# A change to a kernel

A Trainium2 kernel in raw Bass. Each change is traced through the code before it is run; then its result is given, and at the end why.

## The inputs

From the reference program:

~~~python
D_MODEL = 1024
BATCH = 1
SEQ = 128
DEPTH = 1
DEC_BATCH = 1
DEC_SEQ = 512
PAST_LEN = 256
GRID_W = 64
H_Q = 8
H_KV = 2
HD = 128
ROPE_F = HD // 4
ROPE_THETA = 10000.0
Q_BLOCK = 128
D_INNER = 2 * D_MODEL
SSD_P = 64
H_SSD = D_INNER // SSD_P
SSD_G = 8
SSD_N = 128
CONV_K = 5
CHUNK = 128
D_FF = 4 * D_MODEL
ALPHA = (2.0 * DEPTH) ** 0.25
BETA = (8.0 * DEPTH) ** -0.25
EPS = 1e-6
Q_DIM = H_Q * HD
KV_DIM = H_KV * HD
BC_DIM = SSD_G * SSD_N
XBC_DIM = D_INNER + 2 * BC_DIM
DT_DIM = 2 * H_SSD
GATE_DIM = 2 * D_MODEL
IN_DIM = Q_DIM + 2 * KV_DIM + D_INNER + XBC_DIM + DT_DIM + GATE_DIM
SPLIT_IDX = [Q_DIM, Q_DIM + KV_DIM, Q_DIM + 2 * KV_DIM, Q_DIM + 2 * KV_DIM + D_INNER,
             Q_DIM + 2 * KV_DIM + D_INNER + XBC_DIM, Q_DIM + 2 * KV_DIM + D_INNER + XBC_DIM + DT_DIM]
kernel_name = "hybrid_gqa_ssd_diffusion_prefix_step"
~~~

The reference program's inputs, by name, type and shape:

~~~text
x_prompt: float32 [1, 128, 1024]
x_sample: float32 [1, 512, 1024]
cache_k: float32 [1, 1, 256, 2, 128]
cache_v: float32 [1, 1, 256, 2, 128]
state_ssd: float32 [1, 1, 2, 32, 64, 128]
c: float32 [1, 1024]
c_ctx: float32 [1024]
w_mod: float32 [1, 1024, 6144]
b_mod: float32 [1, 6144]
w_in: float32 [1, 1024, 9792]
q_norm: float32 [1, 128]
k_norm: float32 [1, 128]
conv_w: float32 [1, 5, 4096]
conv_b: float32 [1, 4096]
a_log: float32 [1, 2, 32]
dt_bias: float32 [1, 2, 32]
d_skip: float32 [1, 32]
ssd_norm: float32 [1, 2048]
w_attn_o: float32 [1, 1024, 1024]
w_ssd_o: float32 [1, 2048, 1024]
w_out: float32 [1, 1024, 1024]
ln1_g: float32 [1, 1024]
ln1_b: float32 [1, 1024]
w_mlp1: float32 [1, 1024, 4096]
b_mlp1: float32 [1, 4096]
w_mlp2: float32 [1, 4096, 1024]
b_mlp2: float32 [1, 1024]
ln2_g: float32 [1, 1024]
ln2_b: float32 [1, 1024]
~~~

## The kernel

This version passes the check below. Parts that the changes do not touch are left out, as marked.

~~~python
import math
from contextlib import ExitStack, contextmanager
import concourse.bass as bass
from concourse import mybir
F32 = mybir.dt.float32
F32R = mybir.dt.float32r
ACT = mybir.ActivationFunctionType
ALU = mybir.AluOpType
AX = mybir.AxisListType
P = 128
D = 1024
KT = D // P
CTX, LAT, PAST = 128, 512, 256
NT = (CTX + LAT) // P
HQ, HKV, HD = 8, 2, 128
DI = 2 * D
NH, SP_ = 32, 64
NG, NS = 8, 128
R = NH // NG
BC = NG * NS
# ... lines 21 to 26 left out
C_Z = HQ * HD + 2 * HKV * HD
# ... lines 28 to 30 left out
TP = CTX + 2 + LAT + 2
HALF = TP // 2
NCONV = CTX + 2 + LAT
BW = 256
# ... lines 35 to 41 left out
def count(sem, step=1, start=0):
    return {"sem": sem, "step": step, "base": start, "k": 0, "round": None, "per": 0}
def value(c, back=0):
    v = c["step"] * (c["base"] + c["k"] - back)
    assert v > 0, "a wait stands where there is something to wait for"
    return v if c["round"] is None else c["round"] * (c["per"] * c["step"]) + v
def step(c, n=1):
    c["k"] += n
    return c["step"]
def due(c, back=0):
    step(c)
    return value(c, back)
# ... lines 54 to 69 left out
def build(nc, a, outs):
    y_p, y_s, out_k, out_v, out_st = outs
    scratch = lambda n, shape: nc.dram_tensor(n, shape, F32, kind="Internal").ap()
    xs_d = scratch("xs_nat", (NT, P, DI))
    bn_d = scratch("b_nat", (NT, P, BC))
    bct_d = scratch("bc_t", (NT, P, 2 * NG, P))
    qkt_d = scratch("qk_t", (HQ + HKV, P, NT * P))
    kct_d = scratch("cached_k_t", (P, HKV * PAST))
    v_d = scratch("v_nat", (NT, P, HKV * HD))
    acs_d = scratch("decay_sums_t", (2, NT, NH, P))
    y_d = scratch("y_nat", (NT, P, DI))
    z_d = scratch("z_nat", (NT, P, DI))
    g_d = scratch("gates_t", (2 * KT, P, TP))
    hb_d = scratch("h_back", (NT, P, DI))
    m1_d = scratch("attention_branch", (KT, P, TP))
    gr_d = scratch("gate_rows", (2, KT, 2, P))
    with ExitStack() as ctx:
        def sb(n, shape, dt=F32):
            return ctx.enter_context(nc.sbuf_tensor(n, shape, dt))
        def sem(n):
            return ctx.enter_context(nc.semaphore(n))
# ... lines 91 to 100 left out
        dts = sb("dts", [P, NT, 2 * NH])
        dta = sb("dta", [P, NT, 2 * NH])
        dec = sb("dec", [P, NT, 3, 2 * NH])
        sdt = dec[:, :, 1]
# ... lines 105 to 108 left out
        dsk = sb("dsk", [P, NH])
# ... lines 110 to 112 left out
        AR = (nc.sbuf_top - A0) // 4
        arena = nc.alloc_sbuf_tensor_at("arena", [P, AR], F32, offset=A0)
# ... lines 115 to 136 left out
        c1 = Carve()
# ... lines 138 to 142 left out
        cq = Carve()
# ... lines 144 to 146 left out
        c2 = Carve(c1.at)
# ... lines 148 to 156 left out
        dtu = c2(3, NT, 2 * NH)
        mrow = t5.rearrange("p t n -> p (t n)")[0:4, 0:2 * BW]
        c2.at = -(-c2.at // 8) * 8
# ... lines 160 to 166 left out
        kct = c2(HKV * PAST)
        dtt = c2(TP)[0:2 * NH]
        acst = c2(NT * P)[0:2 * NH]
        c5 = Carve()
# ... lines 171 to 196 stand in the diff
        kcT = c4(HKV, PAST)
        pr = c4(2, LAT + PAST)
        sm = c4(2, 16)
# ... lines 200 to 207 stand in the diff
        yl = nc.alloc_sbuf_tensor_at("yl", [P, 2 * KT, TP], F32R, offset=A0 + 4 * YW)
        c6 = Carve(2 * YW)
        yst = c6(DI)
        gat = c6(2, TP)
# ... lines 212 to 229 left out
        acc = ctx.enter_context(nc.psum_tensor("acc", [P, 4, 512], F32))
        tp = ctx.enter_context(nc.psum_tensor("tp", [P, 4, 512], F32))
        modp = tp[:, 2, 0:8 * KT].rearrange("p (b c) -> p b c", c=4)
        names = """rows_in rows_turned silu_ok x_in xn_ok hi_of_h h_ok modc_ok mod_used mod_hi_done mod_lo_done
# ... lines 234 to 243 stand in the diff
            back_ok xwb_ok mod_copied pad_ok var_ok dev_ok y_out yc_out yc_in yt_in yt_ok y_turned y_hi y_ok
            gm_in gb_ok merge_sum
            merge_hi merge_ok gate_turned gate_copied gate_out rows2_in x1_ok h2_hi h2_ok relu_ok square_ok
            ff_ok final_ok out_done norm_in g1_in hb_first_out""".split() + [f"mod_in{r}" for r in range(KT)]
        s = {n: ctx.enter_context(nc.semaphore(n)) for n in names}
        OPEN = ("nat_out", "conv_out", "zst_out", "gst_out", "qts_out")
        pair = lambda n: [count(s[n + b], 16, 1 if n in OPEN else 0) for b in "01"]
        W = lambda ap: ap.rearrange("(k p) n -> p k n", p=P)
        w_mod, w_in = W(a["w_mod"][0]), W(a["w_in"][0])
        w_ao, w_so, w_out = W(a["w_attn_o"][0]), W(a["w_ssd_o"][0]), W(a["w_out"][0])
        w_1, w_2 = W(a["w_mlp1"][0]), W(a["w_mlp2"][0])
        block = ctx.enter_context(nc.Block())
# ... lines 256 to 276 left out
        def block_done(p):
            if p < N_ZP:
                return p // NT if p % NT == NT - 1 else None
            return DI // BW + (p - N_ZP) // 4 if (p - N_ZP) % 4 == 3 else None
# ... lines 281 to 283 left out
        def _(sp):
# ... lines 285 to 299 left out
                sp.dma_start(raw[:, slot], src).then_inc(raws[slot]["sem"], step(raws[slot]))
# ... lines 301 to 310 left out
                sp.dma_start(mraw[:, b], w_mod[:, :, (8 + b) * BW:(9 + b) * BW]).then_inc(mraws[b]["sem"], step(mraws[b]))
# ... lines 312 to 320 left out
                        sp.wait_ge(lo["sem"], value(lo, 2))
# ... lines 322 to 324 left out
                    sp.wait_ge(mlo["sem"], value(mlo, 2))
                    sp.dma_start(mraw[:, b], w_mod[:, :, bass.ds(i * (2 * BW) + (10 + b) * BW, BW)]).then_inc(mraws[b]["sem"], step(mraws[b]))
# ... lines 327 to 331 left out
                            sp.wait_ge(lo["sem"], value(lo, 2))
                        load(b, src[:, :, bass.ds(i * (2 * BW) + (col + b * BW), BW)])
            def block(src, col, b):
                step(lo)
                sp.wait_ge(lo["sem"], value(lo, 2))
                load(b % 2, src[:, :, col + b * BW:col + (b + 1) * BW])
# ... lines 338 to 340 left out
            sp.dma_start(nrow[:, 1], a["k_norm"][0].partition_broadcast(P)).then_inc(s["norm_in"], 16)
# ... lines 342 to 345 left out
            sp.dma_start(kcr, hk(a["cache_k"])).then_inc(s["kcr_in"], 16)
            for c in pair("nat_out"):
                step(c, 2 * (RX + RB))
                sp.wait_ge(c["sem"], value(c))
            for c in pair("conv_out"):
# ... lines 351 to 383 stand in the diff
                for p in range(pieces["k"], pieces["k"] + n):
                    b = block_done(p)
                    if b is None:
                        continue
                    if b + 4 < DI // BW:
                        block(w_in, C_Z, b + 4)
                    elif b + 4 < DI // BW + 2 * D // BW:
                        block(w_in, C_G, b + 4 - DI // BW)
                    elif b + 4 < DI // BW + 2 * D // BW + 4:
# ... lines 393 to 425 stand in the diff
                weights(F_LAT[c - 1])
# ... lines 427 to 461 stand in the diff
            sp.wait_ge(s["yc_out"], 16)
            step(yo, 4)
            sp.wait_ge(yo["sem"], value(yo))
            sp.dma_start(flat(yy), y_d[0]).then_inc(s["yc_in"], 16)
            weights(F_END)
            sp.wait_ge(s["att_ok"], HQ + HKV)
# ... lines 468 to 471 left out
                sp.wait_ge(c["sem"], value(c))
            def gate_in(k):
                sp.dma_start(gat[:, k % 2], g_d[k]).then_inc(gat_in[k % 2]["sem"], step(gat_in[k % 2]))
# ... lines 475 to 493 left out
                    sp.wait_ge(lo["sem"], value(lo, 2))
# ... lines 495 to 497 left out
                sp.wait_ge(c["sem"], value(c))
# ... lines 499 to 506 left out
                        sp.wait_ge(lo["sem"], value(lo, 2))
# ... lines 508 to 519 left out
                    sp.wait_ge(lo["sem"], value(lo, 2))
# ... lines 521 to 525 left out
                        sp.wait_ge(lo["sem"], value(lo, 2))
# ... lines 527 to 530 left out
                        sp.wait_ge(lo["sem"], value(lo, 2))
# ... lines 532 to 535 left out
                        sp.wait_ge(lo["sem"], value(lo, 2))
# ... lines 537 to 543 left out
                    sp.wait_ge(lo["sem"], value(lo, 2))
# ... lines 545 to 548 left out
                    sp.wait_ge(lo["sem"], value(lo, 2))
                load(b % 2, w_2[:, 3 * KT:4 * KT, b * BW:(b + 1) * BW])
            sp.wait_ge(lo["sem"], value(lo, 1))
# ... lines 552 to 559 left out
        def _(po):
# ... lines 561 to 566 left out
                po.wait_ge(turned["sem"], due(turned))
                po.dma_start(dst, nst[:, u]).then_inc(nat_out[u]["sem"], step(nat_out[u]))
            def store_conv(u, g):
                po.wait_ge(silu["sem"], due(silu))
                to = bct_d[:, :, g]
                po.dma_start(to[0], cvs[:, u, 0:P]).then_inc(conv_out[u]["sem"], step(conv_out[u]))
                po.dma_start(to[1:NT].rearrange("c p o t -> p c (o t)"),
                                                cvs[:, u, 2 + P:NCONV].rearrange("p (c t) -> p c t", t=P)).then_inc(conv_out[u]["sem"], step(conv_out[u]))
# ... lines 575 to 588 left out
            flat = lambda t: t.rearrange("p h q -> p (h q)")
            def heads_out(h0):
                for h in (h0, h0 + 1):
                    po.wait_ge(copied["sem"], due(copied))
                    po.dma_start(qkt_d[h], qts[:, h % 2]).then_inc(qo[h % 2]["sem"], step(qo[h % 2]))
# ... lines 594 to 603 left out
            po.wait_ge(free["sem"], value(free))
# ... lines 605 to 610 left out
            po.wait_ge(s["qk_copied"], HQ + 1)
            po.dma_start(kct_d, kct).then_inc(s["kct_out"], 16)
            step(copied)
            heads_out(8)
            zo, go = pair("zst_out"), pair("gst_out")
            pieces = count(s["acc_ready"])
            def stores(n):
# ... lines 618 to 628 stand in the diff
                        po.dma_start(g_d[u], gst[:, u % 2]).then_inc(go[u % 2]["sem"], step(go[u % 2]))
                step(pieces, n)
            def barred(n):
                b = n % 2
                po.wait_ge(s[f"abc_in{b}"], 16 * (n // 2 + 1))
                po.tensor_tensor(abc[:, b], abc[:, b], bars.rearrange("p (d t) -> p d t", d=2).unsqueeze(2).broadcast_to([P, 2, R, P]),
                                 ALU.add).then_inc(s["abc_ok"], 1)
# ... lines 636 to 673 left out
                po.wait_ge(free["sem"], due(free))
                po.dma_start(m1_d[n], ast[:, n % 2]).then_inc(ao[n % 2]["sem"], step(ao[n % 2]))
            for c in ao:
                po.wait_ge(c["sem"], value(c))
# ... lines 678 to 685 left out
        def _(pe):
# ... lines 687 to 690 left out
            def mul(out, l, r, first=True, last=True):
                return pe.matmul(out, l, r, start=first, stop=last)
# ... lines 693 to 711 left out
                pe.wait_ge(mlo["sem"], due(mlo))
                mod_block(whi[:, r % 2], wlo[:, r % 2], acc[0:4, r // 2, r % 2 * BW:(r % 2 + 1) * BW]).then_inc(mod_used["sem"], step(mod_used))
# ... lines 714 to 720 left out
                        pe.wait_ge(free["sem"], value(free, 2))
# ... lines 722 to 725 left out
                    last.then_inc(ready["sem"], step(ready))
# ... lines 727 to 738 left out
                    pe.wait_ge(free["sem"], value(free, 2))
                t_pass(slot, sub, u, mh, ml).then_inc(ready["sem"], step(ready))
# ... lines 741 to 745 left out
                        pe.wait_ge(free["sem"], value(free, 2))
# ... lines 747 to 750 left out
                    last.then_inc(ready["sem"], step(ready))
            def turn_tile(n):
                pe.wait_ge(silu["sem"], due(silu))
                step(tfree)
                if some(tfree, 1):
                    pe.wait_ge(tfree["sem"], value(tfree, 1))
# ... lines 757 to 759 left out
                last.then_inc(turned["sem"], step(turned))
# ... lines 761 to 763 left out
                        pe.wait_ge(lo["sem"], due(lo))
# ... lines 765 to 768 left out
                    pe.wait_ge(mlo["sem"], due(mlo))
                    mod_block(mwh[:, b], mwl[:, b], tp[0:4, 2, b * BW:(b + 1) * BW]).then_inc(mod_used["sem"], step(mod_used))
                if turning:
                    turn_tile(3)
                pe.wait_ge(mrows["sem"], due(mrows))
                step(mcopied)
                pe.wait_ge(mcopied["sem"], value(mcopied, 1))
                out = tp[:, 3, 0:16].rearrange("p (b c) -> p b c", c=4)
                mod_columns(out, mrow, 4).then_inc(mcols["sem"], step(mcols))
# ... lines 778 to 787 left out
            pe.wait_ge(mcopied["sem"], value(mcopied))
            pe.wait_ge(tfree["sem"], value(tfree))
# ... lines 790 to 799 left out
                        pe.wait_ge(lo["sem"], due(lo))
                        n_block(b, mh, ml)
            def qkv_block(n):
                pe.wait_ge(lo["sem"], due(lo))
# ... lines 804 to 809 left out
                    pe.wait_ge(tfree["sem"], value(tfree, 2))
# ... lines 811 to 814 left out
                    last.then_inc(turned["sem"], step(turned))
# ... lines 816 to 842 left out
            pe.wait_ge(tfree["sem"], value(tfree))
# ... lines 844 to 852 left out
            last.then_inc(turned["sem"], step(turned))
# ... lines 854 to 858 left out
                    pe.wait_ge(lo["sem"], due(lo))
                step(free)
                pe.wait_ge(free["sem"], value(free, 2))
# ... lines 862 to 865 left out
                last.then_inc(ready["sem"], step(ready))
            def gate_half(n):
                unit, part = n // 2, n % 2
                slot, sub = unit // 2 % 2, unit % 2
                if n % 4 == 0:
                    pe.wait_ge(lo["sem"], due(lo))
                if part == 0:
                    step(free)
                    pe.wait_ge(free["sem"], value(free, 1))
# ... lines 875 to 881 left out
                    last.then_inc(ready["sem"], step(ready))
            def fill(n):
                for p in range(pieces["k"], pieces["k"] + n):
                    if p < N_ZP:
                        z_tile(p)
# ... lines 887 to 904 stand in the diff
                else:
                    if some(stc):
                        pe.wait_ge(stc["sem"], value(stc))
                    step(stc, 2)
                for k in (0, 1):
                    w = slice(k * R * SP_, (k + 1) * R * SP_)
# ... lines 911 to 931 stand in the diff
                    if some(qok, 2):
# ... lines 933 to 951 stand in the diff
            pe.wait_ge(stc["sem"], value(stc))
            h0t, h0c = count(s["h0_turned"]), count(s["h0_ok"])
            for d, buf in enumerate(h0raw):
# ... lines 955 to 958 left out
                        pe.wait_ge(h0c["sem"], value(h0c, 2))
# ... lines 960 to 962 left out
                    last.then_inc(h0t["sem"], step(h0t))
            bst, bfree, xwo = count(s["back_ready"]), count(s["back_ok"]), count(s["xwb_ok"])
            for j in range(1, 4):
# ... lines 966 to 978 stand in the diff
                fill(F_LAT[c - 1])
# ... lines 980 to 991 stand in the diff
            score, prob = count(s["score_ready"]), count(s["prob_ok"])
            expd, pv, pvf = count(s["exp_ok"]), count(s["pv_ready"]), count(s["att_ok"])
            pt_turned, pt_free = count(s["p_turned"]), count(s["p_copied"])
            pe.wait_ge(s["att_in"], 16 * 5)
# ... lines 996 to 1001 left out
                        pe.wait_ge(expd["sem"], value(expd, 2))
# ... lines 1003 to 1009 left out
                        pe.wait_ge(expd["sem"], value(expd, 2))
                    for r in range(R):
                        last = mul(acc[:, 2 * u, r * P:(r + 1) * P], qT[:, R * g + r, LAT:], qT[:, HQ + g, LAT:])
                last.then_inc(score["sem"], step(score))
            def turn_p(n):
                u = n % 2
                pe.wait_ge(prob["sem"], due(prob))
                step(pt_free)
                if some(pt_free, 1):
                    pe.wait_ge(pt_free["sem"], value(pt_free, 1))
                for j in range(6 if n < N_SCORE else R):
                    last = pe.transpose(tp[:, j // 4, (j % 4) * P:(j % 4 + 1) * P], pr[:, u, j * P:(j + 1) * P], ident)
                last.then_inc(pt_turned["sem"], step(pt_turned))
# ... lines 1023 to 1025 left out
                    pe.wait_ge(pvf["sem"], value(pvf, 2))
# ... lines 1027 to 1095 left out
        def _(act):
# ... lines 1097 to 1107 left out
            def out_of_acc(dst, src, func):
                act.wait_ge(ready["sem"], due(ready))
                act.activation(dst, src, func).then_inc(free["sem"], step(free))
# ... lines 1111 to 1226 left out
            act.wait_ge(s["dt_abs"], 1)
            act.activation(dtu[:, 1], dtu[:, 0], ACT.Exp, scale=-1.0).then_inc(steps["sem"], step(steps))
# ... lines 1229 to 1234 stand in the diff
            act.activation(acst[:, 0:4 * P], tp[0:2 * NH, 0], ACT.Copy)
            act.activation(acst[:, 4 * P:], tp[0:2 * NH, 1, NT * 2 * NH:NT * 2 * NH + P], ACT.Copy).then_inc(s["acst_ok"], 1)
            for n in range(2, 5):
                act.wait_ge(s["rot_ok"], n - 1)
# ... lines 1239 to 1243 left out
            act.activation(kct, tp[:, 2], ACT.Copy).then_inc(qc["sem"], step(qc))
            for c in nat_out + conv_out:
                act.wait_ge(c["sem"], value(c))
            zo, go = pair("zst_out"), pair("gst_out")
            pieces = count(s["acc_ready"])
            def weights(n):
# ... lines 1250 to 1260 stand in the diff
                            for z in zo:
                                act.wait_ge(z["sem"], value(z))
# ... lines 1263 to 1268 left out
            e_ok, quad, stc = count(s["e_ok"]), count(s["states_ready"]), count(s["st_copied"])
            zin, tho, sqi, sqo = count(s["z_in"], 16), count(s["th_ok"]), count(s["sq_in"]), count(s["sq_ok"])
            flat = lambda t: t.rearrange("p h q -> p (h q)")
            def exps(n):
                b, c, g = n % 2, n // NG, n % NG
                act.wait_ge(s["abc_ok"], n + 1)
                if n >= 2:
                    act.wait_ge(s["group_ready"], n - 1)
                for d in range(2):
                    for r in range(R):
# ... lines 1279 to 1284 stand in the diff
                    act.activation(flat(buf)[:, q * 512:(q + 1) * 512], bank, ACT.Copy).then_inc(stc["sem"], step(stc))
            def tanhs(q):
# ... lines 1287 to 1289 left out
                if some(tho, 2):
                    act.wait_ge(s["gz_ok"], value(tho, 2))
                act.activation(th[:, q % 2], zc[:, q * 512:(q + 1) * 512], ACT.Tanh, scale=0.5).then_inc(tho["sem"], 1)
            def squares(c, q):
# ... lines 1294 to 1299 stand in the diff
            exps(0)
            weights(1)
# ... lines 1302 to 1305 left out
            act.wait_ge(s["v_out"], 16)
# ... lines 1307 to 1483 left out
        def _(dve):
# ... lines 1485 to 1487 left out
            def do(ins):
                ins.then_inc(dv["sem"], step(dv))
                dve.wait_ge(dv["sem"], value(dv))
# ... lines 1491 to 1560 left out
            def convolve(n, ct):
# ... lines 1562 to 1568 left out
                for t in range(1, TAPS):
                    ins = dve.scalar_tensor_tensor(o, x[:, t:t + NCONV], w(t), o, ALU.mult, ALU.add)
# ... lines 1571 to 1595 left out
            heads = lambda ap: ap.rearrange("p t (h d) -> p (t h) d", d=HD)
# ... lines 1597 to 1604 left out
            def rotated(n):
# ... lines 1606 to 1624 left out
                dve.tensor_tensor(rot[:, n % 2, 1:NT], q[:, 1:NT], t5[:, 1:NT], ALU.add).then_inc(s["rot_ok"], 1)
                dve.wait_ge(s["rot_ok"], n + 1)
            dve.wait_ge(s["dt_turned"], 1)
            do(dve.tensor_tensor(dtu[:, 2], tp[:, 2, 0:NT * 2 * NH].rearrange("p (t h) -> p t h", t=NT), mid(dtb), ALU.add))
            do(dve.tensor_scalar(dtu[:, 0], dtu[:, 2], -1.0, None, ALU.mult))
            dve.tensor_tensor(dtu[:, 0], dtu[:, 0], dtu[:, 2], ALU.max).then_inc(s["dt_abs"], 1)
            do(dve.tensor_scalar(dtu[:, 2], dtu[:, 2], 0.0, None, ALU.max))
# ... lines 1632 to 1637 stand in the diff
            rotated(0)
# ... lines 1639 to 1645 stand in the diff
            for n in range(2, 5):
                squared(n)
# ... lines 1648 to 1660 left out
            dve.wait_ge(s["v_out"], 16)
            dve.wait_ge(s["dsk_in"], 16)
            pieces = count(s["acc_ready"])
            def weights(n):
                for p in range(pieces["k"], pieces["k"] + n):
                    b = block_done(p)
# ... lines 1667 to 1688 stand in the diff
                dve.wait_ge(cbo["sem"], value(cbo))
# ... lines 1690 to 1699 stand in the diff
                    dve.wait_ge(s["y_out"], 16 * (c - 1))
                    dve.wait_ge(s["sq_ok"], 4 * (c - 1))
                dve.tensor_tensor(yy[:, h], v(tp[:, 2]), f4(dec[:, c, 0], q), ALU.mult)
                do(dve.tensor_tensor(tq, v(tp[:, 3]), f4(dec[:, c, 0, NH:], q), ALU.mult))
# ... lines 1704 to 1718 stand in the diff
                h = slice(8 * q, 8 * q + 8)
                dve.tensor_tensor(yy[:, h], before, v(banks(q)[0]), ALU.add).then_inc(qok["sem"], step(qok))
                dve.wait_ge(qok["sem"], value(qok))
            def gated(q):
                w = slice(q * 512, (q + 1) * 512)
                dve.wait_ge(tho["sem"], due(tho))
# ... lines 1725 to 1744 stand in the diff
            back, bok, xwo = count(s["back_ready"]), count(s["back_ok"]), count(s["xwb_ok"])
            backr = count(s["back_ready"])
            dve.wait_ge(s["h0_ok"], 8)
            dve.wait_ge(s["yc_out"], 16)
            for j, c in ((1, 4), (2, 3), (3, 2)):
                def back_scaled(q):
# ... lines 1751 to 1760 stand in the diff
                        back_scaled(q + 1)
                    h = slice(8 * q, 8 * q + 8)
                    do(dve.tensor_tensor(backs[j][:, h], backs[j - 1][:, h], f4(dec[:, c, 2, NH:], q), ALU.mult))
                    dve.wait_ge(backr["sem"], due(backr))
                    ins = dve.tensor_tensor(backs[j][:, h], backs[j][:, h], v(acc[:, 2 + q % 2]), ALU.add)
                    ins.then_inc(bok["sem"], step(bok))
# ... lines 1767 to 1773 stand in the diff
                    weighted(g)
                    weights(F_LAT_G[g])
# ... lines 1776 to 1783 stand in the diff
                combined(3, yy[:, 24:32])
                gated(3)
# ... lines 1786 to 1809 left out
            def att_lower(h):
                dve.wait_ge(ahi["sem"], due(ahi))
                if h < HQ:
                    cols = (slice(h, h + 1), slice(CTX + 2, NCONV))
                    src = tp[:, 2 + h % 2].unsqueeze(1)
                else:
                    cols = (slice(R * (h - HQ), R * (h - HQ) + R), slice(0, CTX))
                    src = tp[:, 2 + h % 2].rearrange("p (r t) -> p r t", r=R)
# ... lines 1818 to 1853 left out
            def y_lower(n):
                t = TILES[n]
                for j in range(4):
                    dve.wait_ge(yhi["sem"], due(yhi))
                    part = (slice(4 * j, 4 * j + 4), slice(tok(t), tok(t) + P))
# ... lines 1859 to 2000 left out
~~~

## The check

Each version is built for the chip and then run in the instruction-level simulator with its race detector on. The run must end, and the outputs must be finite and agree with the reference within bounds. A version can fail by a data race, a semaphore race, a deadlock, NaN or inf, wrong values, a read of memory that it has not written, or a refusal by the build. The simulator fills memory that was never written with NaN and refuses most reads of bytes that still belong to an earlier tile.

## Change 1, to the kernel above

~~~diff
--- before.py
+++ after.py
@@ -171,26 +171,27 @@
         hF = c5(NH, SP_)
         hB = c5(NH, SP_)
         yy = c5(NH, SP_)
-        c5.at = max(c5.at, cq.at)
-        zst = c5(2, NT, BW)
-        gst = zst.rearrange("p a t n -> p (a t n)")[:, 0:2 * TP].rearrange("p (a t) -> p a t", a=2)
+        xwf = c5(2, 8, SP_)
+        assert c5.at >= cq.at
+        gst = c5(2, TP)
+        zst = gst.rearrange("p a t -> p (a t)")[:, 0:NT * BW].rearrange("p (t n) -> p t n", t=NT)
+        assert c5.at <= c1.at
+        zc = c5(DI)
         c5x = c5.at
-        xdf, xdb, xwf = (c5(2, 8, SP_) for _ in range(3))
         ee = c5(2, 2, R, P)
         cb = c5(NG * P)
-        c5.at += NG * P
-        zc = c5(DI)
         tq = c5(8, SP_)
-        c5.at = AR - 7 * DI // 2
-        assert c5.at >= c2.at - NT * P - TP
+        c5.at = AR - 11 * 1024
         abc = c5(2, 2, R, P)
-        bcx = c5(2 * NG, P)
-        bnx = c5(NG, NS)
-        xs = c5(NH, SP_)
+        xs1, bn1, ct1 = c5(NH, SP_), c5(NG, NS), c5(NG, P)
+        assert c5.at >= c2.at
+        h0b = c5.at - NG * P
+        ct0, btx, bn0, xs0 = c5(NG, P), c5(NG, P), c5(NG, NS), c5(NH, SP_)
+        xs, bnx, ctx_t = (xs0, xs1), (bn0, bn1), (ct0, ct1)
         xwb = cst[:, K_COS:K_COS + 8 * P].rearrange("p (s h q) -> p s h q", h=8, q=SP_)
         th = cst[:, K_COS:K_COS + 8 * P].rearrange("p (s n) -> p s n", s=2)
         backs = (hB, yy, zc.rearrange("p (h q) -> p h q", q=SP_), hB)
-        h0raw = (zc, bcx.rearrange("p g t -> p (g t)"))
+        h0raw = (zc, arena[:, h0b:h0b + DI])
         c4 = Carve()
         vn = c4(NT, HKV * HD)
         vc = c4(PAST // P, HKV * HD)
@@ -200,8 +201,8 @@
         assert c4.at <= 4096
         c4.at = c5x
         pT = c4(2, (LAT + PAST) // P, LAT)
-        assert c4.at <= c5x + 3 * 1024 + 2048 + 2048
-        c4.at = AR - 7 * DI // 2
+        assert c4.at <= AR - 6400
+        c4.at = AR - 6400
         qT = c4(HQ + HKV, NT * P)
         YW = 2 * KT * TP
         yh = nc.alloc_sbuf_tensor_at("yh", [P, 2 * KT, TP], F32R, offset=A0)
@@ -234,10 +235,10 @@
             mod_rows mod_cols cond_hi cond_lo raw_in0 raw_in1 mraw_in0 mraw_in1 hi_done lo_done w_half
             acc_ready acc_free dve_step act_step conv_ok conv_silu turned turned_free nat_out0 nat_out1
             conv_out0 conv_out1 dt_in dt_split dt_hi dt_mm dt_copied dt_turned dt_abs dt_soft dt_sums dt_summed
-            dt_exp dt_ok acst_ok acs_out kcr_in kct_out v_out rot_ok
+            dt_exp dt_ok dt_ln acst_ok acs_out kcr_in kct_out v_out rot_ok
             out_kv zst_out0 zst_out1 gst_out0 gst_out1 qts_out0 qts_out1 score_ready max_ok exp_ok prob_ok
             pv_ready att_hi att_ok att_in
-            gat_in0 gat_in1 gat_ok ast_out0 ast_out1 xs_in x_free bn_in bc_in abc_in0 abc_in1 z_in zc_ok sq_in sq_ok
+            gat_in0 gat_in1 gat_ok ast_out0 ast_out1 xs_in0 xs_in1 bn_in0 bn_in1 bt_in ct_in0 ct_in1 abc_in0 abc_in1 z_in zc_ok sq_in sq_ok
             hb_in dsk_in h0_in h0_turned h0_ok th_ok gz_ok
             cb_ready cb_ok bars_ok abc_ok e_ok m_ok xd_ok group_ready states_ready carried_ok quad_ok
             hb_out st_copied st_out kout_ok qk_turned qk_copied p_turned p_copied back_ready
@@ -351,33 +352,26 @@
                 step(c, 2 * 2 * (RB + RC))
                 sp.wait_ge(c["sem"], value(c))
             flat = lambda t: t.rearrange("p h q -> p (h q)")
-            quad, backr, xfree = count(s["states_ready"]), count(s["back_ready"]), count(s["x_free"])
-            n_abc = count(s["abc_in0"])
-            def scan_x(c):
-                sp.dma_start(flat(xs), xs_d[c]).then_inc(s["xs_in"], 16)
-            def scan_b(c):
-                sp.dma_start(flat(bnx), bn_d[c]).then_inc(s["bn_in"], 16)
-            def scan_bc(c):
-                sp.dma_start(flat(bcx), bct_d[c].rearrange("p g t -> p (g t)")).then_inc(s["bc_in"], 16)
-            def decays_in(c, g):
-                n = n_abc["k"]
-                step(n_abc)
-                if n >= 2:
-                    sp.wait_ge(s["e_ok"], n - 1)
-                src = acs_d[:, c, R * g:R * g + R].rearrange("d r t -> d (r t)").partition_broadcast(P)
-                sp.dma_start(abc[:, n % 2].rearrange("p d r t -> p d (r t)"), src).then_inc(s[f"abc_in{n % 2}"], 16)
+            CHUNKS = (0, 4, 3, 2, 1, 2, 3, 4)
+            xsin, bnin, ctin = pair("xs_in"), pair("bn_in"), pair("ct_in")
+            def scan_in(n):
+                c, b = CHUNKS[n], n % 2
+                sp.dma_start(flat(bnx[b]), bn_d[c]).then_inc(bnin[b]["sem"], step(bnin[b]))
+                sp.dma_start(flat(xs[b]), xs_d[c]).then_inc(xsin[b]["sem"], step(xsin[b]))
+            def b_in(c):
+                sp.dma_start(btx, bct_d[c][:, 0:NG]).then_inc(s["bt_in"], 16)
+            def c_in(c, b):
+                sp.dma_start(ctx_t[b], bct_d[c][:, NG:]).then_inc(ctin[b]["sem"], step(ctin[b]))
+            def h_in(c, q):
+                w = slice(q * 512, (q + 1) * 512)
+                sp.dma_start(flat(hB)[:, w], hb_d[c][:, w]).then_inc(s["hb_in"], 16)
             sp.dma_start(dsk[:], a["d_skip"][0].partition_broadcast(P)).then_inc(s["dsk_in"], 16)
-            scan_x(0)
-            scan_b(0)
-            scan_bc(0)
+            scan_in(0)
+            b_in(0)
+            c_in(0, 0)
             for b in range(4, 6):
                 block(w_in, C_Q, b)
-            for b in range(2):
-                block(w_in, C_Z, b)
-            sp.wait_ge(s["acs_out"], 32)
-            decays_in(0, 0)
-            decays_in(0, 1)
-            for b in range(2, 4):
+            for b in range(4):
                 block(w_in, C_Z, b)
             pieces = count(s["acc_ready"])
             def weights(n):
@@ -393,33 +387,27 @@
                         block(w_ao, 0, b + 4 - DI // BW - 2 * D // BW)
                 step(pieces, n)
             weights(F_CTX)
-            sp.wait_ge(s["kct_out"], 16)
+            sp.wait_ge(s["rot_ok"], 5)
             h0 = lambda d: a["state_ssd"][0, 0, d].rearrange("(j h) q n -> (h q) j n", h=2)
             sp.dma_start(h0raw[0].rearrange("p (j n) -> p j n", n=NS), h0(0)).then_inc(s["h0_in"], 16)
+            sp.wait_ge(s["kct_out"], 16)
+            scan_in(1)
             sp.wait_ge(s["cb_ready"], 1)
             sp.dma_start(h0raw[1].rearrange("p (j n) -> p j n", n=NS), h0(1)).then_inc(s["h0_in"], 16)
+            b_in(1)
             for g in range(NG):
                 weights(F_CTX_G[g])
-                if g + 2 < NG:
-                    decays_in(0, g + 2)
-            step(quad, 4)
-            sp.wait_ge(quad["sem"], value(quad))
-            scan_b(NT - 1)
-            sp.wait_ge(xfree["sem"], due(xfree))
-            scan_x(NT - 1)
+            sp.wait_ge(s["quad_ok"], 4)
+            scan_in(2)
             weights(F_H0)
-            for j, c in enumerate((4, 3, 2)):
+            sp.wait_ge(s["h0_turned"], 8)
+            c_in(1, 0)
+            c_in(2, 1)
+            for n in range(3, 6):
                 for q in range(4):
                     weights(F_BACK)
-                step(backr, 4)
-                sp.wait_ge(backr["sem"], value(backr))
-                scan_b(c - 1)
-                scan_x(c - 1)
-                if j == 1:
-                    decays_in(1, 0)
-                    decays_in(1, 1)
-            sp.wait_ge(s["h0_turned"], 8)
-            scan_bc(1)
+                sp.wait_ge(s["back_ready"], 4 * (n - 2))
+                scan_in(n)
             zo = pair("zst_out")
             yo = count(s["y_out"], 16)
             for c in range(1, NT):
@@ -427,35 +415,35 @@
                 if c == 1:
                     sp.wait_ge(s["hb_first_out"], 16)
                     sp.wait_ge(s["hb_out"], 16 * 3)
-                    sp.dma_start(flat(hB), hb_d[c]).then_inc(s["hb_in"], 16)
+                    for q in range(4):
+                        h_in(c, q)
                     for z in zo:
-                        step(z, DI // BW // 2)
+                        step(z, DI // BW)
                         sp.wait_ge(z["sem"], value(z))
                     sp.dma_start(zc, z_d[c]).then_inc(s["z_in"], 16)
+                elif c + 1 < NT:
+                    sp.wait_ge(s["quad_ok"], 4 * c)
+                    scan_in(c + 4)
+                    c_in(c + 1, c % 2)
                 for g in range(NG):
                     weights(F_LAT_G[g])
-                    if g + 2 < NG:
-                        decays_in(c, g + 2)
-                    elif c + 1 < NT:
-                        decays_in(c + 1, g + 2 - NG)
-                step(quad, 4)
-                sp.wait_ge(quad["sem"], value(quad))
-                if c + 1 < NT:
-                    scan_b(c + 1)
-                    scan_bc(c + 1)
-                    sp.dma_start(flat(hB), hb_d[c + 1]).then_inc(s["hb_in"], 16)
-                    sp.wait_ge(xfree["sem"], due(xfree))
-                    scan_x(c + 1)
+                    if c + 1 < NT:
+                        if g == 0:
+                            sp.wait_ge(s["cb_ready"], c + 1)
+                            b_in(c + 1)
+                        if g % 2 == 1:
+                            sp.wait_ge(s["states_ready"], 4 * c + g // 2 + 1)
+                            h_in(c + 1, g // 2)
                 sp.wait_ge(s["sq_ok"], 4 * c)
                 sp.dma_start(zc, z_d[(c + 1) % NT]).then_inc(s["z_in"], 16)
-            sp.wait_ge(s["group_ready"], NT * NG)
+            sp.wait_ge(s["states_ready"], 4 * NT)
             for c in pair("qts_out"):
                 step(c, (HQ + HKV) // 2)
                 sp.wait_ge(c["sem"], value(c))
             sp.wait_ge(s["v_out"], 16)
+            sp.dma_start(qT[:, HQ:], qkt_d.rearrange("h p t -> p h t")[:, HQ:]).then_inc(s["att_in"], 16)
             sp.dma_start(qT[:, 0:HQ], qkt_d.rearrange("h p t -> p h t")[:, 0:HQ]).then_inc(s["att_in"], 16)
-            sp.wait_ge(xfree["sem"], due(xfree))
-            sp.dma_start(qT[:, HQ:], qkt_d.rearrange("h p t -> p h t")[:, HQ:]).then_inc(s["att_in"], 16)
+            sp.wait_ge(s["quad_ok"], 4 * NT)
             sp.dma_start(kcT.rearrange("p h t -> p (h t)"), kct_d).then_inc(s["att_in"], 16)
             sp.dma_start(vn, v_d.rearrange("t p c -> p t c")).then_inc(s["att_in"], 16)
             sp.dma_start(vc, hk(a["cache_v"])).then_inc(s["att_in"], 16)
@@ -618,11 +606,12 @@
                 for p in range(pieces["k"], pieces["k"] + n):
                     if p < N_ZP:
                         step(free)
-                        if block_done(p) is not None:
-                            b = p // NT
+                        b, t = p // NT, p % NT
+                        if t in (2, NT - 1):
+                            part, z = (slice(0, 3), zo[0]) if t == 2 else (slice(3, NT), zo[1])
                             po.wait_ge(free["sem"], value(free))
-                            po.dma_start(z_d.rearrange("t p c -> p t c")[:, :, b * BW:(b + 1) * BW],
-                                         zst[:, b % 2]).then_inc(zo[b % 2]["sem"], step(zo[b % 2]))
+                            po.dma_start(z_d.rearrange("t p c -> p t c")[:, part, b * BW:(b + 1) * BW],
+                                         zst[:, part]).then_inc(z["sem"], step(z))
                     elif (p - N_ZP) % 2 == 1:
                         u = (p - N_ZP) // 2
                         po.wait_ge(free["sem"], due(free))
@@ -887,18 +876,20 @@
                     else:
                         gate_half(p - N_ZP)
                 step(pieces, n)
-            bcin, bnin = count(s["bc_in"], 16), count(s["bn_in"], 16)
+            btin, ctin, bnin = count(s["bt_in"], 16), pair("ct_in"), pair("bn_in")
             cbr, m_ok, xd, grp, quad, qok = (count(s[n]) for n in ("cb_ready", "m_ok", "xd_ok", "group_ready", "states_ready", "quad_ok"))
             car, hbin, stc = count(s["carried_ok"]), count(s["hb_in"], 16), count(s["st_copied"])
-            def products():
-                pe.wait_ge(bcin["sem"], due(bcin))
+            def products(b):
+                pe.wait_ge(btin["sem"], due(btin))
+                pe.wait_ge(ctin[b]["sem"], due(ctin[b]))
                 if some(qok):
                     pe.wait_ge(qok["sem"], value(qok))
                 for g in range(NG):
-                    last = mul(tp[:, g // 4, (g % 4) * P:(g % 4 + 1) * P], bcx[:, g], bcx[:, NG + g])
+                    last = mul(tp[:, g // 4, (g % 4) * P:(g % 4 + 1) * P], btx[:, g], ctx_t[b][:, g])
                 last.then_inc(cbr["sem"], step(cbr))
-            def states(q, sbk, latent):
+            def states(q, b, sbk, latent):
                 if latent:
+                    pe.wait_ge(hbin["sem"], due(hbin))
                     step(car)
                     if some(car, 1):
                         pe.wait_ge(car["sem"], value(car, 1))
@@ -911,21 +902,21 @@
                     gk = 2 * q + k
                     heads = slice(gk * R, (gk + 1) * R)
                     if latent:
-                        mul(tp[:, 2, w], bcx[:, NG + gk], hF[:, heads])
-                        mul(tp[:, 3, w], bcx[:, NG + gk], hB[:, heads])
-                        last = mul(sbk[:, w], bnx[:, gk], xwf[:, q % 2, k * R:(k + 1) * R])
+                        mul(tp[:, 2, w], ctx_t[b][:, gk], hF[:, heads])
+                        mul(tp[:, 3, w], ctx_t[b][:, gk], hB[:, heads])
+                        last = mul(sbk[:, w], bnx[b][:, gk], xwf[:, q % 2, k * R:(k + 1) * R])
                     else:
                         for h in (0, 2):
                             j = k * R + h
-                            mul(sbk[:, j * SP_:j * SP_ + P], xwf[:, q % 2, j:j + 2], bnx[:, gk])
-                            last = mul(tp[:, 2, j * SP_:j * SP_ + P], xwb[:, q % 2, j:j + 2], bnx[:, gk])
+                            mul(sbk[:, j * SP_:j * SP_ + P], xwf[:, q % 2, j:j + 2], bnx[b][:, gk])
+                            last = mul(tp[:, 2, j * SP_:j * SP_ + P], xwb[:, q % 2, j:j + 2], bnx[b][:, gk])
                 last.then_inc(quad["sem"], step(quad))
-            def scan_group(g, latent):
+            def scan_group(g, b, latent):
                 q, gg = g // 2, g % 2
                 yb, sbk = (acc[:, 2], acc[:, 3]) if q % 2 == 0 else (tp[:, 0], tp[:, 1])
                 if gg == 0:
                     pe.wait_ge(xd["sem"], due(xd))
-                    states(q, sbk, latent)
+                    states(q, b, sbk, latent)
                 pe.wait_ge(m_ok["sem"], due(m_ok))
                 if gg == 0:
                     step(qok)
@@ -933,19 +924,18 @@
                         pe.wait_ge(qok["sem"], value(qok, 2))
                 for r in range(R):
                     j = gg * R + r
-                    mul(yb[:, j * SP_:(j + 1) * SP_], ee[:, g % 2, 0, r], xdf[:, q % 2, j], True, False)
-                    last = mul(yb[:, j * SP_:(j + 1) * SP_], ee[:, g % 2, 1, r], xdb[:, q % 2, j], False, True)
+                    last = mul(yb[:, j * SP_:(j + 1) * SP_], ee[:, g % 2, 0, r], xs[b][:, 8 * q + j])
                 last.then_inc(grp["sem"], step(grp))
             fill(2)
             pe.wait_ge(s["gate_copied"], 2)
             turn_heads(4)
             fill(F_CTX - 2)
             pe.wait_ge(tfree["sem"], value(tfree))
-            products()
-            pe.wait_ge(bnin["sem"], due(bnin))
+            products(0)
+            pe.wait_ge(bnin[0]["sem"], due(bnin[0]))
             for g in range(NG):
                 fill(F_CTX_G[g])
-                scan_group(g, False)
+                scan_group(g, 0, False)
             fill(F_H0)
             pe.wait_ge(s["h0_in"], 32)
             pe.wait_ge(qok["sem"], value(qok))
@@ -966,13 +956,13 @@
                 for q in range(4):
                     fill(F_BACK)
                     if q == 0:
-                        pe.wait_ge(bnin["sem"], due(bnin))
+                        pe.wait_ge(bnin[j % 2]["sem"], due(bnin[j % 2]))
                     pe.wait_ge(xwo["sem"], due(xwo))
                     step(bfree)
                     if some(bfree, 2):
                         pe.wait_ge(bfree["sem"], value(bfree, 2))
                     for k in range(2):
-                        last = mul(acc[:, 2 + q % 2, k * R * SP_:(k + 1) * R * SP_], bnx[:, 2 * q + k],
+                        last = mul(acc[:, 2 + q % 2, k * R * SP_:(k + 1) * R * SP_], bnx[j % 2][:, 2 * q + k],
                                    xwb[:, q % 2, k * R:(k + 1) * R])
                     last.then_inc(bst["sem"], step(bst))
             for c in range(1, NT):
@@ -980,12 +970,12 @@
                 if c == 1:
                     pe.wait_ge(bfree["sem"], value(bfree))
                     pe.wait_ge(h0c["sem"], value(h0c))
-                products()
-                pe.wait_ge(bnin["sem"], due(bnin))
-                pe.wait_ge(hbin["sem"], due(hbin))
+                b = (c + 1) % 2
+                products(b)
+                pe.wait_ge(bnin[b]["sem"], due(bnin[b]))
                 for g in range(NG):
                     fill(F_LAT_G[g])
-                    scan_group(g, True)
+                    scan_group(g, b, True)
             fill(F_END)
             pe.wait_ge(free["sem"], value(free))
             pe.wait_ge(qok["sem"], value(qok))
@@ -1229,6 +1219,8 @@
             act.wait_ge(steps["sem"], value(steps))
             act.activation(dtu[:, 1], dtu[:, 1], ACT.Ln, bias=1.0).then_inc(s["dt_soft"], 1)
             block_out(1, q5[:, 1])
+            act.wait_ge(s["dt_sums"], 1)
+            act.activation(dtu[:, 1], dtu[:, 0], ACT.Ln).then_inc(s["dt_ln"], 1)
             act.wait_ge(s["dt_summed"], 1)
             act.activation(dec[:].rearrange("p t j h -> p j t h"),
                            tp[:, 1:4, 0:NT * 2 * NH].rearrange("p j (t h) -> p j t h", t=NT), ACT.Exp).then_inc(s["dt_exp"], 1)
@@ -1250,11 +1242,11 @@
                 for p in range(pieces["k"], pieces["k"] + n):
                     b = block_done(p)
                     if p < N_ZP:
-                        z = zo[p // NT % 2]
-                        if p % NT == 0:
+                        z = zo[p % NT // 3]
+                        if p % NT in (0, 3):
                             step(z)
                             act.wait_ge(z["sem"], value(z, 1))
-                        out_of_acc(zst[:, p // NT % 2, p % NT], acc[:, p % 2, 0:BW], ACT.Copy)
+                        out_of_acc(zst[:, p % NT], acc[:, p % 2, 0:BW], ACT.Copy)
                     elif (p - N_ZP) % 2 == 1:
                         u = (p - N_ZP) // 2
                         if u == 0:
@@ -1279,6 +1271,13 @@
                         h = d * NH + R * g + r
                         last = act.activation(ee[:, b, d, r], abc[:, b, d, r], ACT.Exp, bias=dta[:, c, h:h + 1])
                 last.then_inc(e_ok["sem"], step(e_ok))
+                if n + 2 < NT * NG:
+                    act.wait_ge(e_ok["sem"], value(e_ok))
+                    decays_in(n + 2)
+            def decays_in(n):
+                c, g = n // NG, n % NG
+                src = acs_d[:, c, R * g:R * g + R].rearrange("d r t -> d (r t)").partition_broadcast(P)
+                act.dma_start(abc[:, n % 2].rearrange("p d r t -> p d (r t)"), src).then_inc(s[f"abc_in{n % 2}"], 16)
             def states_out(q):
                 act.wait_ge(quad["sem"], due(quad))
                 for buf, bank in ((hF, acc[:, 3] if q % 2 == 0 else tp[:, 1]), (hB, tp[:, 2])):
@@ -1294,6 +1293,9 @@
                 act.wait_ge(sqi["sem"], due(sqi))
                 act.activation(zc[:, q * 512:(q + 1) * 512], flat(yy)[:, q * 512:(q + 1) * 512], ACT.Square,
                                accum_out=ysq[:, c, q:q + 1]).then_inc(sqo["sem"], step(sqo))
+            act.wait_ge(s["acs_out"], 32)
+            decays_in(0)
+            decays_in(1)
             weights(2)
             heads_out(4)
             act.wait_ge(s["rot_ok"], 5)
@@ -1632,6 +1634,7 @@
             squared(0)
             dve.wait_ge(s["dt_soft"], 1)
             do(dve.tensor_tensor(dts[:], dtu[:, 2], dtu[:, 1], ALU.add))
+            do(dve.tensor_scalar(dtu[:, 0], dts[:], 1e-37, None, ALU.max))
             do(dve.tensor_tensor(dta[:], dts[:], mid(alg), ALU.mult))
             dve.tensor_scalar(dta[:], dta[:], -1.0, None, ALU.mult).then_inc(s["dt_sums"], 1)
             dve.wait_ge(s["norm_in"], 32)
@@ -1639,7 +1642,8 @@
             squared(1)
             rotated(1)
             dve.wait_ge(s["dt_exp"], 1)
-            dve.tensor_scalar(dta[:], tp[:, 1, 0:NT * 2 * NH].rearrange("p (t h) -> p t h", t=NT), -1.0, None, ALU.mult)
+            dve.wait_ge(s["dt_ln"], 1)
+            dve.tensor_tensor(dta[:], dtu[:, 1], tp[:, 1, 0:NT * 2 * NH].rearrange("p (t h) -> p t h", t=NT), ALU.subtract)
             dve.tensor_scalar(bars, bars, -1e30, None, ALU.mult).then_inc(s["bars_ok"], 1)
             dve.tensor_tensor(sdt, dts[:], sdt, ALU.mult).then_inc(s["dt_ok"], 1)
             dve.wait_ge(s["dt_ok"], 1)
@@ -1667,22 +1671,20 @@
                     if b is not None:
                         split_lo(b % 2)
                 step(pieces, n)
-            xin_, cbr, cbo, e_ok, m_ok = count(s["xs_in"], 16), *(count(s[n]) for n in ("cb_ready", "cb_ok", "e_ok", "m_ok"))
+            xin_, (cbr, cbo, e_ok, m_ok) = pair("xs_in"), (count(s[n]) for n in ("cb_ready", "cb_ok", "e_ok", "m_ok"))
             xd, grp_q, quad, qok = (count(s[n]) for n in ("xd_ok", "group_ready", "states_ready", "quad_ok"))
-            car, xf, tho, gz, sqi = (count(s[n]) for n in ("carried_ok", "x_free", "th_ok", "gz_ok", "sq_in"))
+            car, tho, gz, sqi = (count(s[n]) for n in ("carried_ok", "th_ok", "gz_ok", "sq_in"))
             flat = lambda t: t.rearrange("p h q -> p (h q)")
             v = lambda bank: bank.rearrange("p (h q) -> p h q", q=SP_)
             f4 = lambda t, q: over(t[:, 8 * q:8 * q + 8], 8, SP_)
             banks = lambda q: (acc[:, 2], acc[:, 3]) if q % 2 == 0 else (tp[:, 0], tp[:, 1])
-            def scaled(c, q):
+            def scaled(c, b, q):
                 h = slice(8 * q, 8 * q + 8)
                 if q == 0:
-                    dve.wait_ge(xin_["sem"], due(xin_))
-                dve.tensor_tensor(xdf[:, q % 2], xs[:, h], f4(dts[:, c], q), ALU.mult)
-                dve.tensor_tensor(xdb[:, q % 2], xs[:, h], f4(dts[:, c, NH:], q), ALU.mult)
+                    dve.wait_ge(xin_[b]["sem"], due(xin_[b]))
                 if c == 0:
-                    dve.tensor_tensor(xwb[:, q % 2], xs[:, h], f4(sdt[:, c, NH:], q), ALU.mult)
-                dve.tensor_tensor(xwf[:, q % 2], xs[:, h], f4(sdt[:, c], q), ALU.mult).then_inc(xd["sem"], step(xd))
+                    dve.tensor_tensor(xwb[:, q % 2], xs[b][:, h], f4(sdt[:, c, NH:], q), ALU.mult)
+                dve.tensor_tensor(xwf[:, q % 2], xs[b][:, h], f4(sdt[:, c], q), ALU.mult).then_inc(xd["sem"], step(xd))
             def products_out():
                 dve.wait_ge(cbr["sem"], due(cbr))
                 dve.tensor_copy(cb, tp[:, 0:2].rearrange("p a n -> p (a n)")).then_inc(cbo["sem"], step(cbo))
@@ -1690,10 +1692,10 @@
             def weighted(g):
                 b = e_ok["k"] % 2
                 dve.wait_ge(e_ok["sem"], due(e_ok))
-                for d in range(2):
-                    last = dve.tensor_tensor(ee[:, b, d], ee[:, b, d], cb[:, g * P:(g + 1) * P].unsqueeze(1).broadcast_to([P, R, P]), ALU.mult)
-                last.then_inc(m_ok["sem"], step(m_ok))
-            def carried(c, q):
+                do(dve.tensor_tensor(ee[:, b, 0], ee[:, b, 0], ee[:, b, 1], ALU.add))
+                dve.tensor_tensor(ee[:, b, 0], ee[:, b, 0], cb[:, g * P:(g + 1) * P].unsqueeze(1).broadcast_to([P, R, P]),
+                                  ALU.mult).then_inc(m_ok["sem"], step(m_ok))
+            def carried(c, b, q):
                 h = slice(8 * q, 8 * q + 8)
                 dve.wait_ge(quad["sem"], due(quad))
                 if q == 0 and c > 1:
@@ -1704,15 +1706,10 @@
                 dve.tensor_tensor(hF[:, h], hF[:, h], f4(dec[:, c, 2], q), ALU.mult)
                 do(dve.tensor_tensor(yy[:, h], yy[:, h], tq, ALU.add))
                 dve.tensor_tensor(hF[:, h], hF[:, h], v(banks(q)[1]), ALU.add).then_inc(car["sem"], step(car))
-                skipped(q)
+                skipped(b, q)
                 do(dve.tensor_tensor(yy[:, h], yy[:, h], tq, ALU.add))
-            def skipped(q):
-                ins = dve.tensor_tensor(tq, xs[:, 8 * q:8 * q + 8], f4(dsk[:], q), ALU.mult)
-                if q < 3:
-                    do(ins)
-                else:
-                    ins.then_inc(xf["sem"], step(xf))
-                    dve.wait_ge(xf["sem"], value(xf))
+            def skipped(b, q):
+                do(dve.tensor_tensor(tq, xs[b][:, 8 * q:8 * q + 8], f4(dsk[:], q), ALU.mult))
             def combined(q, before):
                 step(grp_q, 2)
                 dve.wait_ge(grp_q["sem"], value(grp_q))
@@ -1725,20 +1722,19 @@
                 dve.scalar_tensor_tensor(zc[:, w], th[:, q % 2], 1.0, zc[:, w], ALU.add, ALU.mult).then_inc(gz["sem"], step(gz))
                 dve.wait_ge(gz["sem"], value(gz))
                 dve.tensor_tensor(flat(yy)[:, w], flat(yy)[:, w], zc[:, w], ALU.mult).then_inc(sqi["sem"], step(sqi))
-            scaled(0, 0)
+            scaled(0, 0, 0)
             weights(F_CTX)
             products_out()
-            dve.wait_ge(s["kct_out"], 16)
             for g in range(NG):
                 weighted(g)
                 weights(F_CTX_G[g])
                 if g % 2 == 1:
                     if g + 1 < NG:
-                        scaled(0, (g + 1) // 2)
+                        scaled(0, 0, (g + 1) // 2)
                     if g > 1:
-                        skipped(g // 2 - 1)
+                        skipped(0, g // 2 - 1)
                         combined(g // 2 - 1, tq)
-            skipped(3)
+            skipped(0, 3)
             combined(3, tq)
             weights(F_H0)
             step(quad, 4)
@@ -1751,10 +1747,10 @@
                     step(back)
                     if some(back, 2):
                         dve.wait_ge(back["sem"], value(back, 2))
-                    dve.tensor_tensor(xwb[:, q % 2], xs[:, 8 * q:8 * q + 8], f4(sdt[:, c, NH:], q), ALU.mult).then_inc(xwo["sem"], step(xwo))
+                    dve.tensor_tensor(xwb[:, q % 2], xs[j % 2][:, 8 * q:8 * q + 8], f4(sdt[:, c, NH:], q), ALU.mult).then_inc(xwo["sem"], step(xwo))
                 if j == 3:
                     dve.wait_ge(s["hb_first_out"], 16)
-                dve.wait_ge(xin_["sem"], due(xin_))
+                dve.wait_ge(xin_[j % 2]["sem"], due(xin_[j % 2]))
                 back_scaled(0)
                 for q in range(4):
                     if q < 3:
@@ -1767,7 +1763,8 @@
                     weights(F_BACK)
                 dve.wait_ge(bok["sem"], value(bok))
             for c in range(1, NT):
-                scaled(c, 0)
+                b = (c + 1) % 2
+                scaled(c, b, 0)
                 weights(F_LAT[c - 1])
                 products_out()
                 for g in range(NG):
@@ -1776,8 +1773,8 @@
                     if g % 2 == 1:
                         q = g // 2
                         if g + 1 < NG:
-                            scaled(c, q + 1)
-                        carried(c, q)
+                            scaled(c, b, q + 1)
+                        carried(c, b, q)
                         if q:
                             combined(q - 1, yy[:, 8 * q - 8:8 * q])
                             gated(q - 1)
~~~

### Trace

1. Hunks in order.
   - Arena: xdf and xdb go. zst becomes one unit sharing bytes with gst. xs, bn and ct are doubled, btx is single, h0raw[1] lies over ct1+ct0, and abc moves to AR-11264.
   - qT moves to AR-6400.
   - Names: dt_ln, the pairs xs_in, bn_in and ct_in, and bt_in are added; x_free and bc_in go.
   - SP: new scan_in, b_in, c_in and h_in. The decay loads leave this queue, and hB arrives in quarters on hb_in.
   - SP tail: qT loads follow states_ready 20.
   - Pool: z stores split 3+2 tiles.
   - PE: indexed buffers, an hb_in wait per quarter, one matmul per head.
   - ACT: Ln of dt, zst indices, decays_in.
   - DVE: dta carries ln dt, ee halves are summed, and xs, skipped and carried are indexed.

2. Space. hF, hB and yy end at 6144 words, xwf at 7168, gst (2*644) at 8456, zc at 10504, ee at 12552, cb at 13576, tq at 14088. The top part is 2048 (abc) + 2048 + 1024 + 1024 (xs1, bn1, ct1) + 1024 + 1024 + 1024 + 2048 = 11264 words, ending exactly at AR. In the old layout tq ended at 18432 or later, below abc at AR-7168, so AR is at least 25600 if those did not overlap. Then AR-11264 is at least 14336, above 14088. The old assert gives c2.at ≤ AR-5884, so `assert c5.at >= c2.at` at AR-5120 holds. `c5.at <= c1.at` and `c5.at >= cq.at` depend on left-out sizes. So does what abc covers at AR-11264 when ACT loads it before its rot_ok 5 wait. The printed lines leave those open.

3. Decay arithmetic. Is ln dt finite? `dtu[:, 0]` is max(dts, 1e-37), positive. ACT waits dt_sums 1, after DVE has read dtu[:, 1] for dts, then writes dtu[:, 1] and raises dt_ln, which DVE waits for. dta becomes ln dt minus the sum, so exp(abc + dta) equals the old exponential times dt. `ee0 + ee1`, times cb, times xs reproduces both old matmuls. The `do` between the sum and the product orders the same-engine read. The subtract has one PSUM input, which the Trainium skill's PSUM page permits for VectorE.

4. z stores. Tiles 0..2 use zo[0], tiles 3..4 use zo[1]. Each gets 8 stores, and SP steps by DI // BW = 8, so value is 16*(1+8) = 144, consistent with the OPEN base of 1. ACT waits for the previous store of that half before tile 0 or 3. gst starts after both halves' waits. Counts agree.

5. Chunk buffers. CHUNKS by parity: n=0 c0 b0, n=1 c4 b1, n=2 c3 b0, n=3 c2 b1, n=4 c1 b0, n=5 c2 b1, n=6 c3 b0, n=7 c4 b1. Backward j=1,2,3 reads `[j % 2]` = 1,0,1: chunks 4,3,2. Latent c=1..4 reads (c+1)%2 = 0,1,0,1: chunks 1,2,3,4. All match. Overwrites: scan_in(2) waits quad_ok 4; scan_in(3..5) wait back_ready 4, 8, 12; scan_in(6) and (7) wait quad_ok 8 and 12. quad_ok follows group_ready and `skipped`, so the x_free role is covered.

6. B and C. btx is reloaded only after cb_ready 1, 2, 3, 4. ct0 takes chunks 0, 1, 3; ct1 takes 2 and 4. h0raw[1] lands after cb_ready 1, and c_in(1,0) and c_in(2,1) wait h0_turned 8. c_in(3,0) waits quad_ok 8, after chunk 1's last states. Each of ct_in and bt_in has one load outstanding at a time.

7. Decay loads on ACT. exps(n) raises e_ok, waits for its own value, then loads n+2 into the same half. abc_in0 and abc_in1 each have one DMA in flight, and the pool waits 16*(n//2+1). ee[b] is reused after group_ready n-1, and DVE's reads precede that. This path is ordered.

8. hb_in. Before, one DMA of hB per chunk raised hb_in by 16 and PE waited once per chunk. Now SP at c == 1 runs
   `for q in range(4): h_in(c, q)`
   and each h_in ends `.then_inc(s["hb_in"], 16)`. No wait stands between the four. PE has `hbin = count(s["hb_in"], 16)` and in latent states `pe.wait_ge(hbin["sem"], due(hbin))`: 16 at q=0, 32 at q=1, 48 at q=2, 64 at q=3.
   Does 16 mean quarter 0 has landed? Four transfers into different columns of hB are outstanding, all raising hb_in. The Trainium skill's DMA page states that HWDGE completion is not FIFO per issuing engine, that a DMA's increments come from several engines, and that two DMAs in flight on one semaphore let a wait pass before the earlier data has fully landed. The value 16 can be part of quarter 0 plus part of quarter 1, or all of quarter 1. PE would then run `mul(tp[:, 3, w], ctx_t[b][:, gk], hB[:, heads])` on columns still being written.

9. Could another wait close it? The q=0 states also wait xd_ok, bn_in, ct_in, st_copied or carried_ok, and quad_ok. None follows an hB load. SP next waits zst_out and loads zc, again not hb_in. PE's first latent wait has no relation to quarters 1..3 having landed or not. Only the wait for 64 names the total of all four.

10. Later chunks. At c=1, g=1, SP waits states_ready 5 and issues h_in(2, 0), at g=3 h_in(2, 1) after states_ready 6, and so on. PE's wait for quarter (2, 0) is 80, reached only when chunk 2 begins, so up to four loads can be outstanding there as well. The overwrite side is sound, since each quarter's reader has raised states_ready first. The completion side has the same ambiguity: 80 can be met by parts of several quarters.

11. Tail. qT covers AR-6400..AR. After states_ready 20 the last chunk still needs xs1, which ends at AR-7168, below it. bn1's and ct1's last readers are states, already counted. kcT and the V loads wait quad_ok 20. att_in is waited for as 16*5, a full total. No fault appears here.

12. Weighing. Arithmetic, parities and reuse waits hold together. The open layout question at abc rests on unseen sizes. The hb_in fault stands in printed lines and does not depend on a rare schedule: four increments of 16 are always issued with nothing ordering them, and waits for 16 and 32 can be met by different ones. The detector should report it as a semaphore race at the first latent chunk; the unordered read of hB is its consequence. The forecast is a failure by semaphore race.

Verdict before the run: it fails with a semaphore race (chance of passing: 10 in 100).

### Result

The version failed with a semaphore race.

~~~text
SemaphoreRace: PE (I-3868) waits for semaphore $186 hb_in >= 16, which can be met by SP (I-205) (incremented it to 16) and also by SP (I-208) (incremented it to 64): on hardware the wait may pass after either.
~~~

## Trying a fix

Step 8 found it: PE's wait for 16 on hb_in ($186) is met by SP's first quarter (I-205) or its last (I-208, seen at 64). Only the fourfold total is unambiguous; counting names from $186 leaves too few semaphores below 256 for one per quarter.

~~~diff
--- before.py
+++ after.py
@@ -890,5 +890,7 @@
             def states(q, b, sbk, latent):
                 if latent:
-                    pe.wait_ge(hbin["sem"], due(hbin))
+                    if q == 0:
+                        step(hbin, 4)
+                        pe.wait_ge(hbin["sem"], value(hbin))
                     step(car)
                     if some(car, 1):
~~~

PE now waits for 64, 128, 192 and 256, each needing all four quarters. The next chunk's first load follows a states_ready raised after that wait, so no uncounted increment can meet it. All four loads are issued before SP begins the next chunk, so no circular wait is visible. The remaining risk is a hidden second fault, chiefly abc's overlap with unseen carvings. Chance of passing: 83 in 100.

The patched version passed the check.

The pass confirms that the total of all four quarters ends the ambiguity; nothing was run on a chip. The patch cures the fault and keeps the quartered loads, but PE can no longer start on quarter 0 while later quarters load. The try's semaphore count assumes consecutive numbering. "Only the fourfold total is unambiguous" holds for a shared semaphore while all four loads are in flight on it: by that numbering the printed names end at $254, so halves on two semaphores could be another cure if nothing in the left-out lines takes $255.

## Why change 1 failed

The deciding rule is on the Trainium skill's DMA page: two DMAs in flight on one semaphore let a wait pass before the earlier data has landed. The original kernel used one `hb_in` DMA per chunk, issued only after `states_ready` had reached the previous chunk's last count, so one load was outstanding. A chip would be exposed too: PE could multiply by columns of `hB` still being written.

The trace in hindsight. Step 8 decided it, with step 9 excluding other waits and step 10 showing the same ambiguity at 80 for chunk 2. Its words "or all of quarter 1" go too far: the quarters have one shape and one queue, and an engine's increment lands only after that engine's earlier writes, its increment for quarter 0 included, so on a chip a 16 that comes too early is a mix of quarters. The fault stands all the same. The recount agrees: 14088 for `tq`, 11264 for the top carve, 144 for `zst_out`.

Step 2 left the assertions `c5.at <= c1.at` and `c5.at >= cq.at`, and what lies under `abc` at AR-11264, to left-out sizes. The patched version leaves the arena, `decays_in`, the `z` stores and the `ln dt` arithmetic as they were, so its pass settles those doubts as far as the build and simulator go.

To carry over. When one load is split into several, check that each wait either counts on a semaphore with only that part in flight or asks for the total of all the parts in flight on it; while several DMAs that share a semaphore are in flight, an intermediate total does not say which part has landed.
